# A change to a kernel

A Trainium2 kernel in raw Bass. Each change is traced through the code before it is run; then its result is given, and at the end why.

## The inputs

From the reference program:

~~~python
D_MODEL = 1024
BATCH = 1
SEQ = 256
DEPTH = 2
HEAD_DIM = 64
N_MIXERS = 2
MOBA_HEADS = 16
MOBA_BLOCK = 256
MOBA_TOPK = 3
MOBA_Q_CHUNK = 32
DIL_GROUPS = ((128, 1), (512, 4), (2048, 16))
DIL_HEADS_PER_GROUP = 4
DIL_HEADS = DIL_HEADS_PER_GROUP * len(DIL_GROUPS)
DIL_BLOCK = 128
D_FF = 4 * D_MODEL
ROPE_THETA = 10000.0
LN_EPS = 1e-5
DEEPNORM_ALPHA = (2.0 * DEPTH) ** 0.25
DEEPNORM_BETA = (8.0 * DEPTH) ** -0.25
N_LAYERS_A = (DEPTH + N_MIXERS - 1) // N_MIXERS
N_LAYERS_B = DEPTH // N_MIXERS
CONV_DIM = D_MODEL
CONV_KERNEL = 31
RET_QK_DIM = 256
RET_V_DIM = 512
RET_HEADS = D_MODEL // RET_QK_DIM
RET_QK_WIDTH = RET_HEADS * RET_QK_DIM
RET_V_WIDTH = RET_HEADS * RET_V_DIM
RET_CHUNK = 128
ROPE_BASE = 10000.0
N_BRANCHES = 2
IN_SIZES = (CONV_DIM, CONV_DIM, RET_QK_WIDTH, RET_QK_WIDTH, RET_V_WIDTH, RET_V_WIDTH, D_MODEL, D_MODEL)
IN_WIDTH = sum(IN_SIZES)
IN_SPLITS = tuple(int(s) for s in np.cumsum(IN_SIZES)[:-1])
D_FF_2 = 2816
N_EXPERTS = 8
def setup_inputs(seed=0):
    out = dict(first_inputs(seed))
    for name, value in second_inputs(seed + 1).items():
        if name != "x":
            out[name + "_2"] = value
    return out
def setup_inputs(seed=0):
    import zlib
    import numpy as np
    out = dict(_drawn_inputs(seed))
    spreads = {}
    factors = {'b_dw_2': 8.0, 'ln_conv_g_2': 22.118, 'ln_conv_b_2': 23.815}
    for name, (base, spread) in spreads.items():
        noise = np.random.default_rng([zlib.crc32(name.encode()), seed]).standard_normal(out[name].shape)
        drawn = base * np.exp(spread * noise) if base else spread * noise
        out[name] = __import__('jax').numpy.asarray(drawn.astype(out[name].dtype))
    for name, factor in factors.items():
        out[name] = (out[name] * factor).astype(out[name].dtype)
    return out
~~~

## The kernel

This version passes the check below. Parts that the changes do not touch are left out, as marked.

~~~python
from contextlib import ExitStack
import numpy as np
import concourse.bass as bass
from concourse import mybir
P = 128
S = 256
D = 1024
KT = D // P
TT = S // P
UNIT = 2048
RAWS = 4
HEAD = 64
HALF_HIDDEN = 2048
# ... lines 14 to 19 stand in the diff
TAPS = 31
ALPHA = float(4.0 ** 0.25)
EPS = 1e-5
# ... lines 23 to 27 left out
I32 = mybir.dt.int32
# ... lines 29 to 31 left out
AX = mybir.AxisListType
PCOL = {}
_n = 0
# ... lines 35 to 41 stand in the diff
NPAR = _n
ORDER = [("ada0", 24, "ada"), ("ada1", 24, "ada"),
         ("aqk", 8, "T"), ("av", 4, "N"), ("ao", 4, "T"),
# ... lines 45 to 56 left out
def plan():
# ... lines 58 to 61 left out
    for name, n, kind in ORDER:
        p = Phase()
        p.name, p.n, p.kind, p.g0, p.uses0 = name, n, kind, g, list(uses)
        p.moe = name in ("gu1", "dn1")
        p.g_e, p.uses_e = (33, eu) if p.moe else (0, [0] * RAWS)
        p.raw_back = None if prev_n is None else [
            min(prev_n - i for i in range(prev_n) if i % RAWS == s) if prev_n > s else RAWS for s in range(RAWS)]
# ... lines 69 to 75 stand in the diff
        ga = {"gu": n // 2, "pb": n, "pq": n, "pv": n, "pr": n, "pg": n}.get(name[:2], 0)
# ... lines 77 to 83 stand in the diff
        prev_n = n
        phases[name] = p
# ... lines 86 to 90 left out
PH, STREAM = plan()
TOTAL = PH["gu1"].g0 + 33 * EXPERTS
LOOKAHEAD = 2
def lin(const, *terms):
    for reg, k in terms:
        if k and not (isinstance(reg, int) and reg == 0):
            const = reg * k + const
    return const
def build(nc, wstream, xT, par, posb, consts, blockA, decay, outT):
    with ExitStack() as ctx:
        def sb(name, shape, dt=F32):
            return ctx.enter_context(nc.sbuf_tensor(name, shape, dt))
        def sem(name):
            return ctx.enter_context(nc.semaphore(name))
        raw = sb("raw", [P, RAWS, UNIT])
        wh = sb("wh", [P, 2, UNIT], F32R)
        wl = sb("wl", [P, 2, UNIT], F32R)
# ... lines 108 to 114 stand in the diff
        std = sb("std", [P, S])
        rstd = sb("rstd", [P, S])
# ... lines 117 to 120 left out
        st = sb("st", [P, 128])
        ix = sb("ix", [P, 16], U32)
        pos = sb("pos", [P, S], I32)
        work = sb("work", [P, 14592])
# ... lines 125 to 131 stand in the diff
        RG = view(work, 0, 4096, "p (j t) -> p j t", t=S)
        GC = view(work, 4096, 2048, "p (j t) -> p j t", t=S)
# ... lines 134 to 136 left out
        CV = view(work, 10480, 2048, "p (j t) -> p j t", t=S)
        SRC = view(work, 12528, 2048, "p (j t) -> p j t", t=S)
        ON = view(work, 8192, 4096, "p (h n d) -> p h n d", h=RET_HEADS, n=TT)
        RQ = view(ret, 0, 2048, "p (j t) -> p j t", t=S)
        RK = view(ret, 2048, 2048, "p (j t) -> p j t", t=S)
# ... lines 142 to 144 left out
        QK = view(work, 0, 4096, "p (j t) -> p j t", t=S)
        VN = view(work, 4096, 2048, "p (t c) -> p t c", t=TT)
        RC = view(work, 6144, 1024, "p (b c) -> p b c", b=2)
        SS = view(work, 7168, 3 * TRI, "p (g c) -> p g c", g=3)
        PT = view(work, 8320, 3 * TRI, "p (g c) -> p g c", g=3)
        MASK = view(work, 9472, 4 * TRI, "p (g c) -> p g c", g=4)
        COSA = work[:, 11008:11264]
        SINA = work[:, 11264:11520]
# ... lines 153 to 165 stand in the diff
        landed = [sem(f"raw_landed{s}") for s in range(RAWS)]
        hi_split = sem("hi_split")
        lo_split = sem("lo_split")
        consumed = sem("consumed")
        drained_act = sem("drained_act")
        drained_dve = sem("drained_dve")
        consts_in = sem("consts_in")
# ... lines 173 to 182 left out
        hf_ready = sem("hf_ready")
        mh_ready = sem("mh_ready")
        hidden_ready = sem("hidden_ready")
# ... lines 186 to 214 left out
        o_normed = sem("o_normed")
        g_turned = sem("g_turned")
# ... lines 217 to 226 stand in the diff
        c_act = sem("c_act")
        block = ctx.enter_context(nc.Block())
        def run_units(eng, ph, emit, ahead=LOOKAHEAD):
            nb = max((ph.n - ahead) // RAWS, 0)
            if nb > 1:
                with eng.Fori(0, nb) as b:
                    for s in range(RAWS):
                        emit(b, s)
# ... lines 235 to 240 stand in the diff
            if isinstance(b, int) and RAWS * b + s2 >= ph.n:
                i = RAWS * b + s2 - ph.n
                return ph.next, i // RAWS, i % RAWS, (e + 1 if ph.name == "dn1" else e)
            return ph, b + s2 // RAWS, s2 % RAWS, e
        def unit_no(ph, b, s, e, k=1, add=0):
            return lin(k * (ph.g0 + s) + add, (b, k * RAWS), (e, k * ph.g_e))
        @block.sync
        def _(sp):
            sp.dma_start(cs[:], consts).then_inc(consts_in, 16)
            sp.dma_start(pr[:], par).then_inc(par_in, 16)
            def stream(ph, e=0):
                def load(b, s, peeled):
                    if peeled and ph.raw_back is not None:
                        sp.wait_ge(lo_split, lin(2 * (ph.g0 - ph.raw_back[s] + 1), (e, 2 * ph.g_e)))
                    elif not peeled:
                        sp.wait_ge(lo_split, unit_no(ph, b, s, e, 2, -2 * RAWS + 2))
                    sp.dma_start(raw[:, s, :], wstream[unit_no(ph, b, s, e)]).then_inc(landed[s], 16)
                for s in range(min(RAWS, ph.n)):
                    load(0, s, True)
                nb = ph.n // RAWS
                if nb > 1:
                    with sp.Fori(1, nb) as b:
                        for s in range(RAWS):
# ... lines 264 to 280 stand in the diff
                    sp.dma_start(x[:], xT).then_inc(x_in, 16)
                    sp.dma_start(pos[:], posb).then_inc(pos_in, 16)
                    sp.dma_start(work[:, 9472:11520], blockA).then_inc(blocka_in, 16)
                if name[:2] == "pb":
                    sp.wait_ge(consumed, 2 * ph.g0)
                    sp.dma_start(ret[:, 8192:8192 + 1536], decay).then_inc(decay_in, 16)
            sp.wait_ge(final, 1)
            sp.dma_start(outT, x[:]).then_inc(out_done, 16)
            sp.wait_ge(out_done, 16)
        @block.scalar
        def _(act):
            A = nc.scalar.activation
# ... lines 293 to 303 left out
            def split_ahead(ph, b, s, e=0):
                split(*ahead_of(ph, b, s, e))
            def filled(ph, b, s, e=0):
                act.wait_ge(consumed, unit_no(ph, b, s, e, 2, 2))
            def columns(name, drain=None):
                ph = PH[name]
                if drain is not None and ph.dd0 > 4:
                    act.wait_ge(drained_dve, ph.dd0)
                def one(b, s):
                    split_ahead(ph, b, s)
                    if drain is not None:
                        filled(ph, b, s)
                        drain(lin(s, (b, RAWS)), ps[:, s, :]).then_inc(drained_act, 1)
                run_units(act, ph, one)
# ... lines 318 to 323 left out
            def layer_norm(src):
# ... lines 325 to 329 left out
                A(std[:], ps[:, 5, 0:S], ACT.Sqrt, bias=col("eps")).then_inc(ln_std, 1)
            nl = [0]
            def relu_phase(name):
                ph, n0 = PH[name], nl[0]
                nl[0] += ph.n
                def one(b, s):
                    split_ahead(ph, b, s)
                    filled(ph, b, s)
                    A(SG, ps[:, s, :], ACT.Relu).then_inc(nonlin, 1)
                    act.wait_ge(hf_ready, lin(n0 + s + 1, (b, RAWS)))
# ... lines 340 to 356 stand in the diff
            act.wait_ge(par_in, 16)
# ... lines 358 to 363 stand in the diff
            columns("ada1")
            act.wait_ge(trig_arg, 1)
            A(cosr[:], std[:], ACT.Sin)
            A(sinr[:], rstd[:], ACT.Sin).then_inc(trig_done, 1)
            def attention(groups, heads_of, g0, h0):
                G = len(heads_of(0))
                for i in range(groups):
                    act.wait_ge(mx_ready, g0 + i + 1)
# ... lines 372 to 419 left out
            for l in range(2):
# ... lines 421 to 431 left out
                for j in range(KT):
                    last = A(SRC[:, j, :], CV[:, j, :], ACT.Silu, bias=col(f"lnc_{l}b", j), scale=col(f"lnc_{l}g", j))
# ... lines 434 to 439 left out
                A(st[:, 80:88], st[:, 64:80].rearrange("p (i c) -> p i c", c=2)[:, :, 1], ACT.Sqrt,
                  bias=col("eps")).then_inc(ostd, 1)
                for i in range(8):
                    act.wait_ge(hf_ready, nl[0] + i + 1)
                    A(mh[:, 2 * i:2 * i + 2, :], RG[:, 2 * i:2 * i + 2, :], ACT.Copy).then_inc(mh_ready, 1)
# ... lines 445 to 447 left out
                xh_from(SRC)
                columns(f"wo{l}")
# ... lines 450 to 456 stand in the diff
                else:
# ... lines 458 to 469 stand in the diff
            steps = [0]
            def link(ins):
                steps[0] += 1
                ins.then_inc(pstep, 1)
                pool.wait_ge(pstep, steps[0])
            T2 = nc.gpsimd.tensor_tensor
            def rope_cos(ntiles, k0, act_total):
                pool.wait_ge(drained_act, act_total)
# ... lines 478 to 506 left out
        def _(dve):
            V = nc.vector
            steps = [0]
            def link(ins):
                steps[0] += 1
                ins.then_inc(vstep, 1)
                dve.wait_ge(vstep, steps[0])
# ... lines 514 to 521 left out
            def split_ahead(ph, b, s, e=0):
                split(*ahead_of(ph, b, s, e))
            def filled(ph, b, s, e=0):
                dve.wait_ge(consumed, unit_no(ph, b, s, e, 2, 2))
            def columns(name, drain=None, extra=None):
                ph = PH[name]
                if drain is not None and ph.da0 > 4:
                    dve.wait_ge(drained_act, ph.da0)
                def one(b, s):
                    split_ahead(ph, b, s)
                    if drain is not None:
                        filled(ph, b, s)
                        drain(b, s, ps[:, s, :]).then_inc(drained_dve, 1)
                    if extra is not None:
                        extra(lin(s, (b, RAWS)))
                run_units(dve, ph, one)
            def rows(name, drain):
                ph = PH[name]
                run_units(dve, ph, lambda b, s: split_ahead(ph, b, s))
                dve.wait_ge(consumed, 2 * (ph.g0 + ph.n))
                for m in range(KT):
                    drain(m, ps[:, m, 0:S]).then_inc(drained_dve, 1)
# ... lines 544 to 571 left out
            nl = [0, 4]
            def relu_phase(name):
                ph, n0, h0 = PH[name], nl[0], nl[1]
                nl[0] += ph.n
                nl[1] += ph.n
                def one(b, s):
                    split_ahead(ph, b, s)
                    i = lin(s, (b, RAWS))
                    dve.wait_ge(nonlin, lin(h0 + s + 1, (b, RAWS)))
                    if n0 or s or b:
                        dve.wait_ge(hidden_ready, lin(n0 + s, (b, RAWS)))
                    V.tensor_tensor(HF, SG, SG, ALU.mult).then_inc(hf_ready, 1)
                    dve.wait_ge(mh_ready, lin(n0 + s + 1, (b, RAWS)))
                    V.tensor_tensor(pair(ml, i), HF, pair(mh, i).bitcast(F32), ALU.subtract).then_inc(hidden_ready, 1)
# ... lines 586 to 605 stand in the diff
            split(PH["ada0"], 0, 1)
            for l in range(2):
                ph = PH[f"ada{l}"]
                av = ada[:, l, :].rearrange("p (i c) -> p i c", c=2)
# ... lines 610 to 615 left out
            dve.wait_ge(drained_dve, PH["aqk"].dd0)
# ... lines 617 to 621 left out
            link(V.tensor_scalar(cosr[:], cosr[:], col("invf"), None, ALU.mult))
# ... lines 623 to 708 left out
            for l in range(2):
# ... lines 710 to 721 left out
                def tap(i, wv=wv, base=base, l=l):
                    for j in range(KT):
# ... lines 724 to 726 left out
                        else:
                            dve.wait_ge(tap_done, lin(base + j + 1 - KT, (i, KT)))
                            ins = V.scalar_tensor_tensor(CV[:, j, :], U[:, j, bass.ds(i, S)],
# ... lines 730 to 785 left out
                def mix_out(b, s, bank, l=l):
                    i = lin(s, (b, RAWS))
                    for a in range(2):
                        last = gated_add(0)(2 * i + a, bank[:, a * S:a * S + S])
                    return last
                columns(f"wo{l}", mix_out)
                link(layer_norm(x[:], f"ln1_{l}g", f"ln1_{l}b"))
# ... lines 793 to 799 stand in the diff
                    link(layer_norm(x[:], "ln2_0g", "ln2_0b"))
                    modulate(1, 0).then_inc(src_ready, 1)
# ... lines 802 to 805 left out
                ixf = st[:, 16:32].rearrange("p (t c) -> p t c", t=2)
# ... lines 807 to 810 left out
                V.tensor_tensor(st[:, 32:34], mx[:, :, 1], mx[:, :, 0], ALU.subtract).then_inc(gap_ready, 1)
                dve.wait_ge(gap_exp, 1)
# ... lines 813 to 839 stand in the diff
                last.then_inc(ln_in, 1)
                layer_norm(x[:], "ln2_1g", "ln2_1b").then_inc(final, 1)
        @block.tensor
        def _(pe):
            mm = nc.tensor.matmul
            def three(out, w, m, start, stop):
                (w_h, w_l), (m_h, m_l) = w, m
                mm(out, w_l, m_h, start=start, stop=False)
                mm(out, w_h, m_l, start=False, stop=False)
# ... lines 849 to 855 stand in the diff
                    w_l = wl[:, s % 2, :].rearrange("p (m k c) -> p m k c", m=2, k=KT)
                    bank_free(b, s)
                    split_ready(ph, b, s, 0, e)
                    if kind == "N":
                        split_ready(ph, b, s, 1, e)
                        for t in range(TT):
                            for k in range(KT):
                                tok = slice(t * P, t * P + P)
                                o = ps[:, s, t * 256:t * 256 + 256].rearrange("p (a c) -> p a c", a=2)
                                mm(o, mll[:, k, tok], w_h[:, :, k, :], start=k == 0, stop=False)
                                mm(o, mhh[:, k, tok], w_l[:, :, k, :], start=False, stop=False)
# ... lines 867 to 881 stand in the diff
                def one(b, s):
                    w_h = wh[:, s % 2, :].rearrange("p (k m c) -> p k m c", k=2, m=KT)
                    w_l = wl[:, s % 2, :].rearrange("p (k m c) -> p k m c", k=2, m=KT)
                    need(b, s)
                    for kk in range(2):
                        split_ready(ph, b, s, kk, e)
                        kt = lin(2 * s + kk, (b, 2 * RAWS))
                        st0 = isinstance(b, int) and b == 0 and s == 0 and kk == 0
                        sp0 = isinstance(b, int) and RAWS * b + s == last_unit and kk == 1
                        for m in range(KT):
                            last = three(ps[:, m, 0:S], (w_h[:, kk, m, :], w_l[:, kk, m, :]),
                                         (mhh[:, kt, :], mll[:, kt, :]), st0, sp0)
                        last.then_inc(consumed, 1)
                for i in range(ph.n):
                    one(i // RAWS, i % RAWS)
# ... lines 897 to 904 left out
            def all_free(ph, e=0):
                pe.wait_ge(drained_act, lin(ph.da0, (e, ph.da_e)))
                pe.wait_ge(drained_dve, lin(ph.dd0, (e, ph.dd_e)))
# ... lines 908 to 1017 left out
            for l in range(2):
# ... lines 1019 to 1056 left out
                for i in range(8):
                    h, dd = i // 2, i % 2
                    pe.wait_ge(o_normed, 8 * l + 2 * h + 2)
                    for a in range(2):
                        for t in range(TT):
                            last = nc.tensor.transpose(
                                ps[:, i, a * S + t * P:a * S + t * P + P],
                                ON[:, h, t, (2 * dd + a) * P:(2 * dd + a) * P + P], ident)
                    last.then_inc(g_turned, 1)
                pe.wait_ge(hidden_ready, hid[0] + 8)
# ... lines 1067 to 1069 left out
                h0 = hid[0]
                hid[0] += 8
                rows(PH[f"ro{l}"], lambda b, s: None)
                moving_ready()
# ... lines 1074 to 1098 stand in the diff
                    for t in range(TT):
                        for k in range(KT):
# ... lines 1101 to 1117 stand in the diff
    return w.reshape(KT, P, n, 2, P).transpose(2, 1, 3, 0, 4).reshape(n, P, UNIT)
def row_units(w):
    n = w.shape[0] // 256
    return w.reshape(n, 2, P, D).transpose(0, 2, 1, 3).reshape(n, P, UNIT)
# ... lines 1122 to 1130 stand in the diff
            cs[64 * h + i, 2, 64 * h + 32 + i] = 1.0
    inv = (1.0 / (np.float32(10000.0) ** (np.arange(0, HEAD, 2, dtype=np.float32) / np.float32(HEAD)))).astype(np.float32)
    ang = (np.arange(S, dtype=np.float32)[:, None] * inv[None]).astype(np.float32)
    rows = np.arange(P) % 32
# ... lines 1135 to 1150 left out
    invf = (np.float32(10000.0) ** (-np.arange(P, dtype=np.float32) / np.float32(P))).astype(np.float32)
    return cs, block_a, decay, invf
def kernel(**inputs):
# ... lines 1154 to 1156 left out
    cs, block_a, decay, invf = shape_constants()
# ... lines 1158 to 1189 left out
        return np.stack([col_units(g), col_units(u)], axis=1).reshape(-1, P, UNIT)
# ... lines 1191 to 1197 left out
    def pcol(name, v):
        par[:, PCOL[name]:PCOL[name] + v.shape[1]] = v
# ... lines 1200 to 1202 left out
    for l in range(2):
# ... lines 1204 to 1206 left out
        pcol(f"bdw_{l}", feat(a["b_dw_2"][l]))
        pcol(f"bada_{l}", feat(a["b_ada_2"][l]))
# ... lines 1209 to 1215 stand in the diff
        "wstream": ws,
        "xT": np.ascontiguousarray(a["x"][0].reshape(S, KT, P).transpose(2, 1, 0)),
# ... lines 1218 to 1228 left out
~~~

## The check

Each version is built for the chip and then run in the instruction-level simulator with its race detector on. The run must end, and the outputs must be finite and agree with the reference within bounds. A version can fail by a data race, a semaphore race, a deadlock, NaN or inf, wrong values, a read of memory that it has not written, or a refusal by the build. The simulator fills memory that was never written with NaN and refuses most reads of bytes that still belong to an earlier tile.

## Change 1, to the kernel above

~~~diff
--- before.py
+++ after.py
@@ -14,6 +14,8 @@
 FF = 2816
 FT = FF // P
 EXPERTS = 8
+BLK = 128
+JOBS = 16
 RET_HEADS = 4
 RET_DK = 256
 RET_DV = 512
@@ -35,7 +37,7 @@
 for _name, _w in ([(f"lnA{i}{c}", KT) for i in range(4) for c in "gb"]
                   + [(f"ln{k}_{l}{c}", KT) for l in range(2) for k in ("c", "1", "2") for c in "gb"]
                   + [(f"bdw_{l}", KT) for l in range(2)] + [(f"bada_{l}", 48) for l in range(2)]
-                  + [("c", KT), ("invf", 1), ("iota8", 8), ("eps", 1), ("wr", 8 * EXPERTS)]
+                  + [("c", KT), ("invf", 1), ("iota", P), ("eps", 1), ("wr", 8 * EXPERTS)]
                   + [(f"wdw_{l}", KT * TAPS) for l in range(2)]):
     PCOL[_name] = _n
     _n += _w
@@ -69,7 +71,7 @@
         p.pair_back = None if prev_n is None else [
             min([prev_n - i for i in range(prev_n) if i % 2 == s]) for s in range(2)]
         if name == "gu1":
-            p.raw_back, p.pair_back = [1] * RAWS, [1, 1]
+            p.raw_back, p.pair_back = [3, 2, 1, 1], [1, 1]
         if prev_n == 3:
             p.raw_back = [3, 2, 1, 1]
         p.da0, p.dd0 = da, dd
@@ -77,7 +79,7 @@
         ga = n if name in ("aqk", "av", "bqk", "bv") else ga
         p.act_drains = ga
         p.dve_drains = {"R": 8, "relu": 0}.get(kind, n - ga)
-        p.da_e, p.dd_e = (11, 19) if p.moe else (0, 0)
+        p.da_e, p.dd_e = (11, 11) if p.moe else (0, 0)
         da, dd = da + p.act_drains, dd + p.dve_drains
         g += n
         uses = [a + b for a, b in zip(uses, slot_uses(n))]
@@ -108,7 +110,9 @@
         x = sb("x", [P, KT, S])
         xh = sb("xh", [P, KT, S], F32R)
         xl = sb("xl", [P, KT, S], F32R)
-        cs = sb("cs", [P, 3, P])
+        cs = sb("cs", [P, 4, P])
+        idr = sb("idr", [P, P], F32R)
+        ji = sb("ji", [P, JOBS + 1], I32)
         pr = sb("pr", [P, NPAR])
         cosr = sb("cosr", [P, S])
         sinr = sb("sinr", [P, S])
@@ -125,7 +129,14 @@
         with ExitStack() as hidden:
             mh = hidden.enter_context(nc.sbuf_tensor("mh", [P, FT, S], F32R))
             ml = hidden.enter_context(nc.sbuf_tensor("ml", [P, FT, S], F32R))
-        ret = sb("ret", [P, 11264])
+        with ExitStack() as mixer:
+            ret = mixer.enter_context(nc.sbuf_tensor("ret", [P, 11264], F32))
+        hnh = sb("hnh", [P, TT, D], F32R)
+        hnl = sb("hnl", [P, TT, D], F32R)
+        jmh = sb("jmh", [P, FT, BLK], F32R)
+        jml = sb("jml", [P, FT, BLK], F32R)
+        gx = sb("gx", [P, TT, BLK], F32R)
+        gt = sb("gt", [P, S], F32R)
         def view(buf, off, width, pat, **kw):
             return buf[:, off:off + width].rearrange(pat, **kw)
         ident, ones, swap = cs[:, 0, :], cs[:, 1, :], cs[:, 2, :]
@@ -153,13 +164,22 @@
         RT = work[:, 11520:12032]
         SG = work[:, 0:512]
         HF = work[:, 512:1024]
-        TMP = view(work, 1024, 512, "p (b c) -> p b c", b=2)
-        LG = view(work, 1536, 16, "p (t e) -> p t e", t=TT)
-        CMB = view(work, 1552, 16, "p (t e) -> p t e", t=TT)
-        CMB2 = view(work, 1568, 16, "p (t e) -> p t e", t=TT)
+        YF = work[:, 1024:2048]
+        LG = view(work, 2048, 16, "p (t e) -> p t e", t=TT)
+        CMB = view(work, 2064, 16, "p (t e) -> p t e", t=TT)
+        CMB2 = view(work, 2080, 16, "p (t e) -> p t e", t=TT)
+        SEL = view(work, 2096, 16, "p (t e) -> p t e", t=TT)
+        SEL2 = view(work, 2112, 16, "p (t e) -> p t e", t=TT)
+        POS = view(work, 2128, 16, "p (t e) -> p t e", t=TT)
+        CNT = work[:, 2144:2152]
+        CUM = view(work, 2152, 4 * 12, "p (i c) -> p i c", i=4)
+        EXPJ = work[:, 2200:2216]
+        STARTJ = work[:, 2216:2232]
+        PJ = view(work, 2232, 2 * JOBS, "p (t j) -> p t j", t=TT)
+        CJ = view(work, 2264, 2 * JOBS, "p (t j) -> p t j", t=TT)
+        WS = work[:, 2296:2297]
+        MJ = view(work, 2304, 4 * 8 * JOBS, "p (t e j) -> p t e j", t=4, e=EXPERTS)
         ACC = view(work, 4096, 2048, "p (j t) -> p j t", t=S)
-        CB = view(work, 6144, 2048, "p (e t) -> p e t", t=S)
-        BC = view(work, 8192, 2048, "p (c m) -> p c m", m=P)
         ps = ctx.enter_context(nc.psum_tensor("ps", [P, 8, 512], F32))
         def col(name, j=0, w=1):
             return pr[:, PCOL[name] + j:PCOL[name] + j + w]
@@ -217,10 +237,23 @@
         logits = sem("logits")
         gap_ready = sem("gap_ready")
         gap_exp = sem("gap_exp")
-        comb_ready = sem("comb_ready")
-        comb_spread = sem("comb_spread")
-        cb_ready = sem("cb_ready")
-        down_scaled = sem("down_scaled")
+        sel_ready = sem("sel_ready")
+        ranked = sem("ranked")
+        jobs_ready = sem("jobs_ready")
+        h_turned = sem("h_turned")
+        h_upper = sem("h_upper")
+        h_rest = sem("h_rest")
+        g_ready = sem("g_ready")
+        xg_filled = sem("xg_filled")
+        xg_hi = sem("xg_hi")
+        xg_lo = sem("xg_lo")
+        gt_filled = sem("gt_filled")
+        gt_copied = sem("gt_copied")
+        yf_done = sem("yf_done")
+        y_hi = sem("y_hi")
+        y_split = sem("y_split")
+        sc_filled = sem("sc_filled")
+        sc_added = sem("sc_added")
         ln_in = sem("ln_in")
         final = sem("final")
         u_ready = sem("u_ready")
@@ -235,6 +268,15 @@
             else:
                 nb = 0
             for i in range(nb * RAWS, ph.n):
+                emit(i // RAWS, i % RAWS)
+        def job_units(eng, ph, emit, middle):
+            for s in range(RAWS):
+                emit(0, s)
+            middle()
+            with eng.Fori(1, (ph.n - LOOKAHEAD) // RAWS) as b:
+                for s in range(RAWS):
+                    emit(b, s)
+            for i in range((ph.n - LOOKAHEAD) // RAWS * RAWS, ph.n):
                 emit(i // RAWS, i % RAWS)
         def ahead_of(ph, b, s, e):
             s2 = s + LOOKAHEAD
@@ -264,17 +306,38 @@
                             load(b, s, False)
                 for i in range(max(nb, 1) * RAWS, ph.n):
                     load(i // RAWS, i % RAWS, False)
+            def jobs(sp):
+                gu, dn = PH["gu1"], PH["dn1"]
+                def load(ph, b, s, j, expert):
+                    if isinstance(b, int) and b == 0:
+                        sp.wait_ge(lo_split, lin(2 * (ph.g0 - ph.raw_back[s] + 1), (j, 2 * ph.g_e)))
+                    else:
+                        sp.wait_ge(lo_split, unit_no(ph, b, s, j, 2, -2 * RAWS + 2))
+                    sp.dma_start(raw[:, s, :], wstream[unit_no(ph, b, s, expert)]).then_inc(landed[s], 16)
+                for s in range(LOOKAHEAD):
+                    load(gu, 0, s, 0, 0)
+                sp.wait_ge(jobs_ready, 1)
+                n_jobs = sp.value_load(ji[0:1, JOBS:JOBS + 1], min_val=EXPERTS, max_val=JOBS - 1)
+                with sp.Fori(0, n_jobs) as j:
+                    expert = sp.value_load(ji[0:1, bass.ds(j, 1)], min_val=0, max_val=EXPERTS - 1)
+                    for s in range(LOOKAHEAD, RAWS):
+                        load(gu, 0, s, j, expert)
+                    with sp.Fori(1, gu.n // RAWS) as b:
+                        for s in range(RAWS):
+                            load(gu, b, s, j, expert)
+                    for i in range(gu.n // RAWS * RAWS, gu.n):
+                        load(gu, i // RAWS, i % RAWS, j, expert)
+                    for i in range(dn.n):
+                        load(dn, i // RAWS, i % RAWS, j, expert)
+                    after = sp.value_load(ji[0:1, bass.ds(j + 1, 1)], min_val=0, max_val=EXPERTS)
+                    for s in range(LOOKAHEAD):
+                        load(gu, 0, s, j + 1, after)
             for name, _, _ in ORDER:
                 ph = PH[name]
                 if name == "dn1":
                     continue
                 if name == "gu1":
-                    with sp.Fori(0, EXPERTS) as e:
-                        stream(PH["gu1"], e)
-                        stream(PH["dn1"], e)
-                    for i in range(LOOKAHEAD):
-                        sp.wait_ge(lo_split, 2 * TOTAL)
-                        sp.dma_start(raw[:, i, :], wstream[TOTAL + i]).then_inc(landed[i], 16)
+                    jobs(sp)
                     continue
                 stream(ph)
                 if name == "ada0":
@@ -340,17 +403,18 @@
                     A(mh[:, :, :].rearrange("p (i a) t -> p i (a t)", a=2)[:, lin(s, (b, RAWS))], HF,
                       ACT.Copy).then_inc(mh_ready, 1)
                 run_units(act, ph, one)
-            def gate_phase(ph, n0, e=0):
+            def gate_unit(ph, n0, e=0, hidden=mh):
+                w = 2 * hidden.shape[2]
                 def one(b, s):
                     split_ahead(ph, b, s, e)
                     if s % 2 == 0:
                         filled(ph, b, s, e)
-                        A(SG, ps[:, s, :], ACT.Silu).then_inc(drained_act, 1)
+                        A(SG[:, 0:w], ps[:, s, 0:w], ACT.Silu).then_inc(drained_act, 1)
                     else:
                         act.wait_ge(hf_ready, lin(n0 + s // 2 + 1, (b, 2), (e, 11)))
-                        A(mh[:, :, :].rearrange("p (i a) t -> p i (a t)", a=2)[:, lin(s // 2, (b, 2))], HF,
+                        A(hidden[:, :, :].rearrange("p (i a) t -> p i (a t)", a=2)[:, lin(s // 2, (b, 2))], HF[:, 0:w],
                           ACT.Copy).then_inc(mh_ready, 1)
-                run_units(act, ph, one)
+                return one
             act.sem_inc(drained_act, 4)
             act.sem_inc(drained_dve, 4)
             act.sem_inc(nonlin, 4)
@@ -358,6 +422,8 @@
             A(cf[:], col("c", 0, KT).unsqueeze(2).broadcast_to([P, KT, 2]), ACT.Silu).then_inc(c_act, 1)
             act.wait_ge(c_act, 1)
             A(ch[:], cf[:], ACT.Copy).then_inc(c_act, 1)
+            act.wait_ge(consts_in, 16)
+            A(idr[:], ident, ACT.Copy)
             split(PH["ada0"], 0, 0)
             split(PH["ada0"], 0, 1)
             columns("ada0")
@@ -450,7 +516,7 @@
                 layer_norm(x[:])
                 xh_from(SRC)
                 if l == 0:
-                    gate_phase(PH["gu0"], nl[0])
+                    run_units(act, PH["gu0"], gate_unit(PH["gu0"], nl[0]))
                     nl[0] += 11
                     columns("dn0")
                     layer_norm(x[:])
@@ -458,12 +524,32 @@
                     act.wait_ge(gap_ready, 1)
                     A(st[:, 34:36], st[:, 32:34], ACT.Exp).then_inc(gap_exp, 1)
                     for i in range(4):
-                        act.wait_ge(comb_spread, i + 1)
-                        A(CB[:, 2 * i:2 * i + 2, :], ps[:, i, :], ACT.Copy).then_inc(cb_ready, 1)
-                    with act.Fori(0, EXPERTS) as e:
-                        gate_phase(PH["gu1"], nl[0], e)
-                        ph = PH["dn1"]
-                        run_units(act, ph, lambda b, s: split_ahead(ph, b, s, e))
+                        act.wait_ge(h_turned, i + 1)
+                        A(hnh[:, i // 2, i % 2 * 512:i % 2 * 512 + 512], ps[:, i, :], ACT.Copy).then_inc(h_upper, 1)
+                    act.sem_inc(yf_done, 1)
+                    def gathered(j):
+                        for q in range(2):
+                            act.wait_ge(xg_filled, lin(2 * q + 1, (j, 4)))
+                            A(xh[:, 4 * q:4 * q + 4, 0:BLK], ps[:, 6, :].rearrange("p (k t) -> p k t", k=4),
+                              ACT.Copy).then_inc(xg_hi, 1)
+                    gathered(0)
+                    act.wait_ge(jobs_ready, 1)
+                    n_jobs = act.value_load(ji[0:1, JOBS:JOBS + 1], min_val=EXPERTS, max_val=JOBS - 1)
+                    gu, dn = PH["gu1"], PH["dn1"]
+                    with act.Fori(0, n_jobs) as j:
+                        one = gate_unit(gu, nl[0], j, jmh)
+                        def middle():
+                            act.wait_ge(gt_filled, j + 1)
+                            A(gt[:], ps[:, 6, 0:S], ACT.Copy)
+                            A(WS, ps[:, 6, S:S + 1], ACT.Copy).then_inc(gt_copied, 1)
+                        job_units(act, gu, one, middle)
+                        gathered(j + 1)
+                        run_units(act, dn, lambda b, s: split_ahead(dn, b, s, j))
+                        act.wait_ge(consumed, unit_no(dn, 0, dn.n, j, 2))
+                        act.wait_ge(gt_copied, j + 1)
+                        A(YF.rearrange("p (h c) -> p h c", h=2), ps[:, 4:6, :], ACT.Copy, scale=WS).then_inc(yf_done, 1)
+                        act.wait_ge(yf_done, j + 2)
+                        A(xh[:, :, BLK:2 * BLK], YF.rearrange("p (m c) -> p m c", m=KT), ACT.Copy).then_inc(y_hi, 1)
                     layer_norm(x[:])
         @block.gpsimd
         def _(pool):
@@ -586,20 +672,22 @@
                 run_units(dve, ph, one)
             def pair(t, i):
                 return t[:, :, :].rearrange("p (i a) t -> p i (a t)", a=2)[:, i]
-            def gate_phase(ph, n0, e=0):
+            def gate_unit(ph, n0, e=0, hidden=(mh, ml)):
+                hh, hl = hidden
+                w = 2 * hh.shape[2]
                 def one(b, s):
                     split_ahead(ph, b, s, e)
                     if s % 2 == 1:
                         filled(ph, b, s, e)
                         dve.wait_ge(drained_act, lin(ph.da0 + s // 2 + 1, (b, 2), (e, ph.da_e)))
                         dve.wait_ge(hidden_ready, lin(n0 + s // 2, (b, 2), (e, 11)))
-                        V.tensor_tensor(HF, SG, ps[:, s, :], ALU.mult).then_inc(hf_ready, 1)
+                        V.tensor_tensor(HF[:, 0:w], SG[:, 0:w], ps[:, s, 0:w], ALU.mult).then_inc(hf_ready, 1)
                         dve.wait_ge(mh_ready, lin(n0 + s // 2 + 1, (b, 2), (e, 11)))
                         i = lin(s // 2, (b, 2))
-                        V.tensor_tensor(pair(ml, i), HF, pair(mh, i).bitcast(F32),
+                        V.tensor_tensor(pair(hl, i), HF[:, 0:w], pair(hh, i).bitcast(F32),
                                         ALU.subtract).then_inc(hidden_ready, 1)
                         V.sem_inc(drained_dve, 1)
-                run_units(dve, ph, one)
+                return one
             dve.wait_ge(c_act, 2)
             V.tensor_tensor(cl[:], cf[:], ch[:].bitcast(F32), ALU.subtract).then_inc(moving, 1)
             split(PH["ada0"], 0, 0)
@@ -793,7 +881,7 @@
                 modulate(l, 1).then_inc(src_ready, 1)
                 rest_of(SRC)
                 if l == 0:
-                    gate_phase(PH["gu0"], nl[0])
+                    run_units(dve, PH["gu0"], gate_unit(PH["gu0"], nl[0]))
                     nl[0] += 11
                     link(V.tensor_scalar(x[:], x[:], ALPHA, None, ALU.mult))
                     rows("dn0", gated_add(1))
@@ -813,27 +901,87 @@
                 link(V.tensor_scalar(st[:, 36:38], st[:, 34:36], 1.0, None, ALU.add))
                 link(V.reciprocal(st[:, 38:40], st[:, 36:38]))
                 link(V.tensor_tensor(st[:, 40:42], st[:, 38:40], st[:, 34:36], ALU.mult))
+                i8, i16 = col("iota", 0, EXPERTS), col("iota", 0, JOBS)
                 for t in range(TT):
-                    V.tensor_scalar(CMB[:, t], col("iota8", 0, 8), ixf[:, t, 0:1], st[:, 38 + t:39 + t],
-                                    ALU.is_equal, ALU.mult)
-                    link(V.tensor_scalar(CMB2[:, t], col("iota8", 0, 8), ixf[:, t, 1:2], st[:, 40 + t:41 + t],
-                                         ALU.is_equal, ALU.mult))
-                link(V.tensor_tensor(CMB, CMB, CMB2, ALU.add))
-                V.tensor_copy(BC, CMB.rearrange("p t e -> p (t e)").unsqueeze(2).broadcast_to([P, 16, P])).then_inc(
-                    comb_ready, 1)
-                link(V.memset(ACC, 0.0))
-                dve.wait_ge(cb_ready, 4)
+                    V.tensor_scalar(SEL[:, t], i8, ixf[:, t, 0:1], None, ALU.is_equal)
+                    V.tensor_scalar(SEL2[:, t], i8, ixf[:, t, 1:2], None, ALU.is_equal)
+                    V.tensor_scalar(CMB[:, t], i8, ixf[:, t, 0:1], st[:, 38 + t:39 + t], ALU.is_equal, ALU.mult)
+                    link(V.tensor_scalar(CMB2[:, t], i8, ixf[:, t, 1:2], st[:, 40 + t:41 + t], ALU.is_equal, ALU.mult))
+                V.tensor_tensor(SEL, SEL, SEL2, ALU.add).then_inc(sel_ready, 1)
+                V.tensor_tensor(CMB, CMB, CMB2, ALU.add)
+                link(V.memset(CUM, 0.0))
+                dve.wait_ge(ranked, 1)
+                link(V.tensor_scalar(POS, ps[:, 5, 0:16].rearrange("p (t e) -> p t e", t=2), float(D), 1000.0,
+                                     ALU.mult, ALU.add))
+                link(V.tensor_tensor(POS, POS, SEL, ALU.mult))
+                V.tensor_scalar(POS, POS, -1000.0, None, ALU.add)
+                link(V.tensor_scalar(CNT, ps[:, 5, 16:24], float(BLK) / D, 1.0, ALU.is_gt, ALU.add))
+                link(V.tensor_copy(CUM[:, 0, 4:12], CNT))
+                for i, d in enumerate((1, 2, 4)):
+                    link(V.tensor_tensor(CUM[:, i + 1, 4:12], CUM[:, i, 4:12], CUM[:, i, 4 - d:12 - d], ALU.add))
+                cum = CUM[:, 3, 4:12]
+                for e in range(EXPERTS):
+                    V.tensor_scalar(MJ[:, 0, e], i16, cum[:, e:e + 1], None, ALU.is_ge)
+                    last = V.tensor_scalar(MJ[:, 1, e], i16, cum[:, e:e + 1], CNT[:, e:e + 1], ALU.is_ge, ALU.mult)
+                link(last)
+                V.tensor_reduce(EXPJ, MJ[:, 0].rearrange("p e j -> p j e"), AX.X, ALU.add)
+                link(V.tensor_reduce(STARTJ, MJ[:, 1].rearrange("p e j -> p j e"), AX.X, ALU.add))
+                V.tensor_copy(ji[:, JOBS:JOBS + 1], cum[:, 7:8])
+                V.tensor_copy(ji[:, 0:JOBS], EXPJ).then_inc(jobs_ready, 1)
+                link(V.tensor_tensor(STARTJ, i16, STARTJ, ALU.subtract))
+                for e in range(EXPERTS):
+                    for t in range(TT):
+                        V.tensor_scalar(MJ[:, t, e], EXPJ, float(e), POS[:, t, e:e + 1], ALU.is_equal, ALU.mult)
+                        last = V.tensor_scalar(MJ[:, 2 + t, e], EXPJ, float(e), CMB[:, t, e:e + 1], ALU.is_equal, ALU.mult)
+                link(last)
+                V.tensor_reduce(PJ, MJ[:, 0:2].rearrange("p t e j -> p t j e"), AX.X, ALU.add)
+                link(V.tensor_reduce(CJ, MJ[:, 2:4].rearrange("p t e j -> p t j e"), AX.X, ALU.add))
+                for t in range(TT):
+                    last = V.scalar_tensor_tensor(PJ[:, t], STARTJ, -float(BLK), PJ[:, t], ALU.mult, ALU.add)
+                link(last)
+                for i in range(4):
+                    dve.wait_ge(h_upper, i + 1)
+                    c = slice(i % 2 * 512, i % 2 * 512 + 512)
+                    V.tensor_tensor(hnl[:, i // 2, c], ps[:, i, :], hnh[:, i // 2, c].bitcast(F32),
+                                    ALU.subtract).then_inc(h_rest, 1)
+                def gather_matrix(j):
+                    for t in range(TT):
+                        last = V.tensor_scalar(gx[:, t, :], col("iota", 0, BLK), PJ[:, t, bass.ds(j, 1)], None,
+                                               ALU.is_equal)
+                    last.then_inc(g_ready, 1)
+                def gathered(j):
+                    for q in range(2):
+                        dve.wait_ge(xg_filled, lin(2 * q + 2, (j, 4)))
+                        V.tensor_copy(xl[:, 4 * q:4 * q + 4, 0:BLK],
+                                      ps[:, 7, :].rearrange("p (k t) -> p k t", k=4)).then_inc(xg_lo, 1)
+                def add_scattered(j):
+                    av = ACC.rearrange("p (q a) t -> p q (a t)", a=2)
+                    for q in range(4):
+                        dve.wait_ge(sc_filled, lin(q + 1, (j, 4)))
+                        V.tensor_tensor(av[:, q], av[:, q], ps[:, 6 + q % 2, :], ALU.add).then_inc(sc_added, 1)
+                gather_matrix(0)
+                V.memset(ACC, 0.0)
+                V.memset(gt[:].bitcast(F32), 0.0)
+                V.memset(xh[:, :, BLK:2 * BLK].bitcast(F32), 0.0)
+                V.memset(xl[:, :, BLK:2 * BLK].bitcast(F32), 0.0).then_inc(y_split, 1)
+                gathered(0)
                 n0 = nl[0]
-                with dve.Fori(0, EXPERTS) as e:
-                    gate_phase(PH["gu1"], n0, e)
-                    ph = PH["dn1"]
-                    run_units(dve, ph, lambda b, s: split_ahead(ph, b, s, e))
-                    dve.wait_ge(consumed, lin(2 * (ph.g0 + ph.n), (e, 2 * ph.g_e)))
-                    for m in range(KT):
-                        V.tensor_tensor(TMP[:, m % 2, :], ps[:, m, 0:S], CB[:, e, :], ALU.mult).then_inc(down_scaled, 1)
-                        dve.wait_ge(down_scaled, lin(m + 1, (e, KT)))
-                        V.tensor_tensor(ACC[:, m, :], ACC[:, m, :], TMP[:, m % 2, :], ALU.add).then_inc(drained_dve, 1)
-                dve.wait_ge(drained_dve, PH["gu1"].dd0 + 19 * EXPERTS)
+                n_jobs = dve.value_load(ji[0:1, JOBS:JOBS + 1], min_val=EXPERTS, max_val=JOBS - 1)
+                gu, dn = PH["gu1"], PH["dn1"]
+                with dve.Fori(0, n_jobs) as j:
+                    one = gate_unit(gu, n0, j, (jmh, jml))
+                    def middle():
+                        add_scattered(j)
+                        dve.wait_ge(gt_filled, j + 1)
+                        gather_matrix(j + 1)
+                    job_units(dve, gu, one, middle)
+                    gathered(j + 1)
+                    run_units(dve, dn, lambda b, s: split_ahead(dn, b, s, j))
+                    dve.wait_ge(y_hi, j + 1)
+                    V.tensor_tensor(xl[:, :, BLK:2 * BLK], YF.rearrange("p (m c) -> p m c", m=KT),
+                                    xh[:, :, BLK:2 * BLK].bitcast(F32), ALU.subtract).then_inc(y_split, 1)
+                add_scattered(n_jobs)
+                dve.wait_ge(sc_added, n_jobs * 4 + 4)
                 link(V.tensor_scalar(x[:], x[:], ALPHA, None, ALU.mult))
                 for m in range(KT):
                     last = gated_add(1)(m, ACC[:, m, :])
@@ -849,7 +997,7 @@
                 return mm(out, w_h, m_h, start=False, stop=stop)
             def split_ready(ph, b, s, half, e):
                 pe.wait_ge(lo_split, unit_no(ph, b, s, e, 2, half + 1))
-            def columns(ph, kind, bank_free, e=0, moving_op=None):
+            def columns(ph, kind, bank_free, e=0, moving_op=None, middle=None):
                 mhh, mll = moving_op or (xh, xl)
                 def one(b, s):
                     w_h = wh[:, s % 2, :].rearrange("p (m k c) -> p m k c", m=2, k=KT)
@@ -867,15 +1015,18 @@
                                 last = mm(o, mhh[:, k, tok], w_h[:, :, k, :], start=False, stop=k == KT - 1)
                         last.then_inc(consumed, 2)
                         return
-                    n = mhh.shape[2]
+                    n = mhh.shape[2] if middle is None else BLK
                     for m in range(2):
                         if m:
                             split_ready(ph, b, s, 1, e)
                         for k in range(KT):
                             last = three(ps[:, s, m * n:m * n + n], (w_h[:, m, k, :], w_l[:, m, k, :]),
-                                         (mhh[:, k, :], mll[:, k, :]), k == 0, k == KT - 1)
+                                         (mhh[:, k, 0:n], mll[:, k, 0:n]), k == 0, k == KT - 1)
                         last.then_inc(consumed, 1)
-                run_units(pe, ph, one, 0)
+                if middle is not None:
+                    job_units(pe, ph, one, middle)
+                else:
+                    run_units(pe, ph, one, 0)
             def rows(ph, need, first_k=0, e=0, hidden=True):
                 mhh, mll = (mh, ml) if hidden else (xh, xl)
                 last_unit = ph.n - 1
@@ -1074,25 +1225,21 @@
                 proj(f"wo{l}", by_dve)
                 layer_norm(x, drained_dve, dve_after(f"wo{l}"))
                 moving_ready()
-                def gate_up(ph, e=0):
-                    if not ph.moe:
-                        all_free(ph)
+                def gate_banks(ph, e=0):
                     def bank(b, s):
-                        if ph.moe and s == 0:
-                            pe.wait_ge(drained_dve, lin(ph.dd0, (b, 1), (e, ph.dd_e)))
                         if isinstance(b, int) and b == 0:
                             return
                         if s % 2 == 0:
                             pe.wait_ge(drained_act, lin(ph.da0 + s // 2 - 1, (b, 2), (e, ph.da_e)))
                         else:
                             pe.wait_ge(drained_dve, lin(ph.dd0 + s // 2 - 1, (b, 2), (e, ph.dd_e)))
-                    columns(ph, "T", bank, e)
-                def down(ph, h0, e=0):
-                    all_free(ph, e)
-                    rows(ph, lambda b, s: pe.wait_ge(hidden_ready, lin(h0 + RAWS * b + s + 1, (e, 11))), e=e)
+                    return bank
                 if l == 0:
-                    gate_up(PH["gu0"])
-                    down(PH["dn0"], hid[0])
+                    all_free(PH["gu0"])
+                    columns(PH["gu0"], "T", gate_banks(PH["gu0"]))
+                    all_free(PH["dn0"])
+                    h0 = hid[0]
+                    rows(PH["dn0"], lambda b, s: pe.wait_ge(hidden_ready, h0 + RAWS * b + s + 1))
                     hid[0] += 11
                     layer_norm(x, drained_dve, dve_after("dn0"))
                 else:
@@ -1101,17 +1248,82 @@
                             last = mm(ps[:, 6, 8 * t:8 * t + 8], SRC[:, k, t * P:t * P + P],
                                       pr[:, PCOL["wr"] + 8 * k:PCOL["wr"] + 8 * k + 8], start=k == 0, stop=k == KT - 1)
                     last.then_inc(logits, 1)
-                    pe.wait_ge(comb_ready, 1)
-                    for q in range(4):
-                        for a in range(2):
+                    all_free(PH["gu1"])
+                    for i in range(4):
+                        for c in range(4):
+                            last = nc.tensor.transpose(ps[:, i, c * P:c * P + P],
+                                                       SRC[:, i % 2 * 4 + c, i // 2 * P:i // 2 * P + P], ident)
+                        last.then_inc(h_turned, 1)
+                    tri = cs[:, 3, :]
+                    pe.wait_ge(sel_ready, 1)
+                    mm(ps[:, 5, 0:8], tri, SEL[:, 0], start=True, stop=True)
+                    mm(ps[:, 5, 8:16], ones, SEL[:, 0], start=True, stop=False)
+                    mm(ps[:, 5, 8:16], tri, SEL[:, 1], start=False, stop=True)
+                    mm(ps[:, 5, 16:24], ones, SEL[:, 0], start=True, stop=False)
+                    mm(ps[:, 5, 16:24], ones, SEL[:, 1], start=False, stop=True).then_inc(ranked, 1)
+                    def gather(j):
+                        pe.wait_ge(g_ready, j + 1)
+                        for q in range(2):
+                            for c, (h_, gone) in enumerate(((hnh, xg_hi), (hnl, xg_lo))):
+                                if q:
+                                    pe.wait_ge(gone, lin(1, (j, 2)))
+                                for a in range(4):
+                                    f = slice((4 * q + a) * P, (4 * q + a) * P + P)
+                                    o = ps[:, 6 + c, a * P:a * P + P]
+                                    mm(o, h_[:, 0, f], gx[:, 0, :], start=True, stop=False)
+                                    last = mm(o, h_[:, 1, f], gx[:, 1, :], start=False, stop=True)
+                                last.then_inc(xg_filled, 1)
+                    def scatter(j):
+                        pe.wait_ge(y_split, j + 1)
+                        for q in range(4):
+                            if q >= 2:
+                                pe.wait_ge(sc_added, lin(q - 1, (j, 4)))
+                            for a in range(2):
+                                o = ps[:, 6 + q % 2, a * S:a * S + S]
+                                mm(o, xh[:, 2 * q + a, BLK:2 * BLK], gt[:], start=True, stop=False)
+                                last = mm(o, xl[:, 2 * q + a, BLK:2 * BLK], gt[:], start=False, stop=True)
+                            last.then_inc(sc_filled, 1)
+                    pe.wait_ge(h_rest, 4)
+                    gather(0)
+                    pe.wait_ge(jobs_ready, 1)
+                    n_jobs = pe.value_load(ji[0:1, JOBS:JOBS + 1], min_val=EXPERTS, max_val=JOBS - 1)
+                    gu, dn = PH["gu1"], PH["dn1"]
+                    h0 = hid[0]
+                    with pe.Fori(0, n_jobs) as j:
+                        pe.wait_ge(xg_hi, lin(2, (j, 2)))
+                        pe.wait_ge(xg_lo, lin(2, (j, 2)))
+                        def middle():
+                            scatter(j)
+                            pe.wait_ge(sc_added, lin(3, (j, 4)))
                             for t in range(TT):
-                                last = mm(ps[:, q, a * S + t * P:a * S + t * P + P], BC[:, 8 * t + 2 * q + a, :], ident,
-                                          start=True, stop=True)
-                        last.then_inc(comb_spread, 1)
-                    pe.wait_ge(cb_ready, 4)
-                    with pe.Fori(0, EXPERTS) as e:
-                        gate_up(PH["gu1"], e)
-                        down(PH["dn1"], hid[0], e)
+                                mm(ps[:, 6, t * P:t * P + P], gx[:, t, :], idr[:], start=True, stop=True)
+                            for t in range(TT):
+                                last = mm(ps[:, 6, S:S + 1], gx[:, t, :].bitcast(F32), CJ[:, t, bass.ds(j, 1)],
+                                          start=t == 0, stop=t == TT - 1)
+                            last.then_inc(gt_filled, 1)
+                        columns(gu, "T", gate_banks(gu, j), j, middle=middle)
+                        pe.wait_ge(gt_copied, j + 1)
+                        pe.wait_ge(sc_added, lin(4, (j, 4)))
+                        gather(j + 1)
+                        pe.wait_ge(yf_done, j + 1)
+                        for i in range(dn.n):
+                            b, s = i // RAWS, i % RAWS
+                            w_h = wh[:, s % 2, :].rearrange("p (k h c) -> p k h c", k=2, h=2)
+                            w_l = wl[:, s % 2, :].rearrange("p (k h c) -> p k h c", k=2, h=2)
+                            pe.wait_ge(hidden_ready, lin(h0 + i + 1, (j, 11)))
+                            for kk in range(2):
+                                split_ready(dn, b, s, kk, j)
+                                kt = 2 * i + kk
+                                first, final_k = kt == 0, kt == FT - 1
+                                for h in range(2):
+                                    o = ps[:, 4 + h, :]
+                                    mm(o, jml[:, kt, :], w_h[:, kk, h, :], start=first, stop=False)
+                                    mm(o, jmh[:, kt, :], w_l[:, kk, h, :], start=False, stop=False)
+                                    last = mm(o, jmh[:, kt, :], w_h[:, kk, h, :], start=False, stop=final_k)
+                                last.then_inc(consumed, 1)
+                    pe.wait_ge(xg_hi, n_jobs * 2 + 2)
+                    pe.wait_ge(xg_lo, n_jobs * 2 + 2)
+                    scatter(n_jobs)
                     layer_norm(x, ln_in, 1)
 def col_units(w):
     n = w.shape[1] // 256
@@ -1122,9 +1334,10 @@
 def feat(v):
     return v.reshape(-1, P).T
 def shape_constants():
-    cs = np.zeros((P, 3, P), np.float32)
+    cs = np.zeros((P, 4, P), np.float32)
     cs[:, 0] = np.eye(P)
     cs[:, 1] = 1.0 / D
+    cs[:, 3] = np.triu(np.ones((P, P)), 1) / D
     for h in range(2):
         for i in range(32):
             cs[64 * h + 32 + i, 2, 64 * h + i] = -1.0
@@ -1209,7 +1422,7 @@
         pcol(f"wdw_{l}", a["w_dw_2"][l].reshape(TAPS, KT, P).transpose(2, 1, 0).reshape(P, KT * TAPS))
     pcol("c", feat(a["c_2"][0]))
     pcol("invf", invf[:, None])
-    pcol("iota8", np.tile(np.arange(8, dtype=np.float32), (P, 1)))
+    pcol("iota", np.tile(np.arange(P, dtype=np.float32), (P, 1)))
     pcol("eps", np.full((P, 1), EPS, np.float32))
     pcol("wr", a["moe_w_router_2"][0].reshape(KT, P, EXPERTS).transpose(1, 0, 2).reshape(P, KT * EXPERTS))
     arrays = {
~~~

### Trace

1. The diff in order.
   - Constants BLK=128 and JOBS=16; `iota8` becomes a 128-wide `iota`.
   - `raw_back` of gu1 becomes [3,2,1,1]; `dd_e` goes from 19 to 11.
   - `cs` gains a fourth plane; `idr` and `ji` are new. `ret` goes into a closed stack, and `hnh, hnl, jmh, jml, gx, gt` overlay its bytes.
   - The small `work` views are redrawn; new semaphores and `job_units` appear.
   - SP loads weights per job. ACT, DVE and PE loop over `n_jobs`: gather, gate/up, down into banks 4 and 5, scatter through banks 6 and 7.
   - The host adds a strict upper triangle divided by D.

2. Space. The overlay is 8192+8192+11264+11264+1024+1024 = 40960 bytes, under the 45056 of `ret`. Growth elsewhere is 512+512+68+480 = 1572 bytes. The declarations at lines 117 to 120 are left out, so a total cannot be formed.

3. Do overlaid bytes still have readers? `hnh` is first written after `h_turned`, which PE raises after its `ro1` and `wo1` matmuls; the Trainium skill's tensor engine page has matmuls complete in program order. `hnl` follows `h_upper`. `jmh` follows `filled` of a gu1 unit. The last users of `mh` and `ml` on PE are behind all three.

4. Work columns. YF is 1024:2048, LG to CJ 2048:2296, WS 2296, MJ 2304:2816, ACC 4096:6144, SRC from 12528. CUM ends at 2200, where EXPJ begins. No overlap.

5. Routing arithmetic. `tri` holds 1/1024 where p < m, so the matmul gives an exclusive rank, scaled back by D. POS is the rank if selected, else -1000. CNT is 1, or 2 above 128 tokens. There are 512 selections in all, so at most 3 experts exceed 128 and n_jobs is 8 to 11, within the declared 8 to 15. EXPJ counts cum <= j, so job 0 is expert 0, matching the early load. STARTJ turns into j minus the expert's first job, and PJ = rank - 128 × that. Unselected tokens stay negative and match no slot. At j = n_jobs EXPJ is 8 and PJ is 0: a finite gather whose result is never used.

6. DVE's own hazards. CMB, POS and the `ji` copies carry no `link`, but each is followed by a linked operation on the strict FIFO queue before its use. DVE's `value_load` of `ji` follows several links after the `ji` copy. SP, ACT and PE wait for `jobs_ready`.

7. Bank 5 holds three ranges. Each group is closed before the next start=True, and the PSUM page says a start clears bits for the bank, not data. Ranges 0:8 and 8:16 keep their values. The same holds for bank 6 with two transposes and the weight column.

8. Raw slots. A job has 22+11 units. At the next job slots 0, 1, 2 were last used by dn units 8, 9, 10 (back 3, 2, 1), slot 3 by unit 7, where back 1 is stricter. For the first job, back 3 on slot 0 awaits split of unit g0-3, later than g0-4. Landed counts per job are 9, 9, 8, 7, as the loads give. The final pair reads units TOTAL and TOTAL+1, as the old code did.

9. Can the strict waits close a cycle? SP's slot 2 and 3 loads need dn unit 10 split, done at dn i=8, before gu 0 and 1 are wanted at i=9 and 10. Those splits wait until dn 10 is consumed, which needs its own split and not theirs. No cycle.

10. Gate banks. Unit 5 in bank 1 waits dd0+1, the drain of pair 0. Unit 20 in bank 0 waits da0+9, the ninth gate drain, unit 16. In job j+1 the peeled units wait for nothing, but PE passed `hidden_ready` h0+11+11j during dn, so all pairs had left banks 0 to 3. For job 0, `h_rest` 4 covers the transposes.

11. Banks 6 and 7. Gather j: xg_filled 4j+1 (bank 6), 4j+2 (bank 7), then q=1 waits xg_hi and xg_lo 2j+1. PE enters the job after both reach 2j+2. Scatter q=0,1 fill 6 and 7; q=2 waits sc_added 4j+1, q=3 waits 4j+2. The transposes into bank 6 wait 4j+3, when DVE may still read only bank 7. Gather j+1 waits gt_copied j+1 and sc_added 4j+4. Could ACT's read of bank 6 meet a DVE read there? DVE's q=2 read is already counted in 4j+3.

12. Middle order. All three engines run `middle` after four units. PE's scatter waits on y_split j+1, raised in advance (the memset for j=0). DVE adds, PE raises gt_filled, DVE rewrites `gx` only after it, and ACT copies `gt` and WS. DVE raises g_ready j+2 there, before PE reaches gather(j+1). ACT and DVE reach `gathered(j+1)` after gu unit 21, which PE has issued by then. No circle.

13. Banks 4 and 5. PE waits yf_done j+1: value 1 from `sem_inc` at j=0, then one per YF copy. ACT reads after consumed 2(g0+11)+66j. WS is ready through gt_copied j+1. At job 0 DVE has read bank 5 before `jobs_ready`. ACT's next YF write needs dn(j+1), which follows scatter(j+1), hence y_split j+2, so DVE has finished reading YF.

14. Halves of `xh` and `xl`. Columns 0:128 are replaced only after gather(j+1), behind the last gu matmul. Columns 128:256 are zeroed before y_split 1, so the first scatter adds zero. `gt` is zeroed too, so job 0 reads no NaN. These memsets go through a F32 bitcast of F32R tensors; zero needs no rounding, though the Trainium skill does not say whether a builder minds.

15. Orientation. `gx` transposed gives slot × token; `idr` is written at the start after consts_in. Down uses w viewed as k, h, 512 columns, matching the row unit layout of 8×128. `h0+i+1` orders hidden tiles 2i and 2i+1. The end runs scatter(n_jobs) and waits for sc_added 4·n_jobs+4. Sums and scales match the old combination.

16. No fault follows from the printed lines. The riskiest access is the reuse of bank 6 for the transposes within a scatter, closed by `pe.wait_ge(sc_added, lin(3, (j, 4)))`. Residual risk sits in builder checks on F32R writes and in unprinted space. The forecast is a pass.

Verdict before the run: it passes the check (chance of passing: 77 in 100).

### Result

The version passed the check.

## Why change 1 passed

A near version failed with a data race:

~~~text
PsumBankConflict: PSUM bank conflict (core 0): Activation READ(ps) and the earlier DVE READ(ps) both use PSUM bank 6, partitions 0-31, and nothing orders them: the earlier instruction is DVE instruction #1819 and engine Activation is only synchronized with DVE instructions through #1814.
Prior Instruction I-7012 : DVE TensorCopy wait:S[xg_filled]>=1 out=[dt.float32r@xl_set:[[2048, 128], [256, 2], [1, 128]]] in=[dt.float32@ps_set+3200:[[4096, 128], [256, 2], [1, 128]]]  update:S[xg_lo]++1
[cut]
~~~

From that version to this one (the hunks that bear on the fault; 2 others are left out):

~~~diff
--- before.py
+++ after.py
@@ -529,8 +529,7 @@
                     act.sem_inc(yf_done, 1)
                     def gathered(j):
-                        for q in range(4):
-                            act.wait_ge(xg_filled, lin(q + 1, (j, 4)))
-                            A(xh[:, 2 * q:2 * q + 2, 0:BLK],
-                              ps[:, 6 + q % 2, :].rearrange("p (k c t) -> p k c t", k=2, c=2)[:, :, 0, :],
+                        for q in range(2):
+                            act.wait_ge(xg_filled, lin(2 * q + 1, (j, 4)))
+                            A(xh[:, 4 * q:4 * q + 4, 0:BLK], ps[:, 6, :].rearrange("p (k t) -> p k t", k=4),
                               ACT.Copy).then_inc(xg_hi, 1)
                     gathered(0)
@@ -952,9 +951,8 @@
                     last.then_inc(g_ready, 1)
                 def gathered(j):
-                    for q in range(4):
-                        dve.wait_ge(xg_filled, lin(q + 1, (j, 4)))
-                        V.tensor_copy(xl[:, 2 * q:2 * q + 2, 0:BLK],
-                                      ps[:, 6 + q % 2, :].rearrange("p (k c t) -> p k c t", k=2, c=2)[:, :, 1, :]
-                                      ).then_inc(xg_lo, 1)
+                    for q in range(2):
+                        dve.wait_ge(xg_filled, lin(2 * q + 2, (j, 4)))
+                        V.tensor_copy(xl[:, 4 * q:4 * q + 4, 0:BLK],
+                                      ps[:, 7, :].rearrange("p (k t) -> p k t", k=4)).then_inc(xg_lo, 1)
                 def add_scattered(j):
                     av = ACC.rearrange("p (q a) t -> p q (a t)", a=2)
@@ -1266,15 +1264,14 @@
                     def gather(j):
                         pe.wait_ge(g_ready, j + 1)
-                        for q in range(4):
-                            if q >= 2:
-                                pe.wait_ge(xg_hi, lin(q - 1, (j, 4)))
-                                pe.wait_ge(xg_lo, lin(q - 1, (j, 4)))
-                            for a in range(2):
-                                f = slice((2 * q + a) * P, (2 * q + a) * P + P)
-                                for c, h_ in enumerate((hnh, hnl)):
-                                    o = ps[:, 6 + q % 2, (2 * a + c) * P:(2 * a + c) * P + P]
+                        for q in range(2):
+                            for c, (h_, gone) in enumerate(((hnh, xg_hi), (hnl, xg_lo))):
+                                if q:
+                                    pe.wait_ge(gone, lin(1, (j, 2)))
+                                for a in range(4):
+                                    f = slice((4 * q + a) * P, (4 * q + a) * P + P)
+                                    o = ps[:, 6 + c, a * P:a * P + P]
                                     mm(o, h_[:, 0, f], gx[:, 0, :], start=True, stop=False)
                                     last = mm(o, h_[:, 1, f], gx[:, 1, :], start=False, stop=True)
-                            last.then_inc(xg_filled, 1)
+                                last.then_inc(xg_filled, 1)
                     def scatter(j):
                         pe.wait_ge(y_split, j + 1)
~~~

The place most easily broken is the evacuation of the gathered tiles, where two engines drain PSUM side by side. In this version `o = ps[:, 6 + c, a * P:a * P + P]` puts the upper part (`hnh`) in bank 6 and the rest (`hnl`) in bank 7. ACT then reads only `ps[:, 6, :]`, and DVE only `ps[:, 7, :]`. Separate increments of `xg_filled`, 4j+1 and 4j+2 for the first half, release them.

The near version put both parts in one bank, `6 + q % 2`, and released both readers with the same `lin(q + 1, (j, 4))`. Its message names an Activation read and a DVE read of bank 6 that nothing orders. I-7012 reads from `ps_set+3200`, which is 128 words into bank 6 (start 3072), the `hnl` chunk, after `S[xg_filled]>=1`. The columns were disjoint, but the rule counts banks. The PE waits on `xg_hi` and `xg_lo` only protected later matmul writes, not one reader from the other.

The rule is in the message and in the Trainium skill's PSUM page: two engines on one bank and quadrant collide, reads against reads included. Later reuse is held by `pe.wait_ge(xg_hi, lin(2, (j, 2)))`, its `xg_lo` twin, and `pe.wait_ge(sc_added, lin(3, (j, 4)))`. The chip itself: not run.

The trace in hindsight. The forecast was right. Step 11 decided it: it assigns 4j+1 to bank 6 and 4j+2 to bank 7, counts the waits correctly, and closes the later meeting of ACT and DVE in bank 6 through 4j+3. It never asks outright whether the two `gathered` readers can share a bank, which is the near version's fault, so the main protection is recorded but not tested. The pass settles step 14's doubt over the F32 bitcast memsets and step 2's unformed space total, whose lines 117 to 120 are left out.

To carry over. When ACT and DVE both evacuate PSUM after the same producer, check that each reads its own bank or that a wait orders them; disjoint columns of one bank do not separate even two reads.
